# A change to a kernel

A Trainium2 kernel in raw Bass. Each change is traced through the code before it is run; then its result is given, and at the end why.

## The inputs

From the reference program:

~~~python
D_MODEL = 1024
BATCH = 1
SEQ = 512
DEPTH = 2
GRID_W = 64
CTX_LEN = 256
INNER = 2 * D_MODEL
NA_HEADS = 16
NA_DIM = D_MODEL // NA_HEADS
NA_WIDTH = NA_HEADS * NA_DIM
NA_WIN_H = 8
NA_WIN_W = 16
ML_HEADS = 4
ML_DIM = D_MODEL // ML_HEADS
ML_WIDTH = ML_HEADS * ML_DIM
ML_CHUNK = 64
HG_HEADS = 16
HG_KDIM = 128
HG_VDIM = INNER // HG_HEADS
HG_KW = HG_HEADS * HG_KDIM
HG_VW = HG_HEADS * HG_VDIM
HG_CHUNK = 32
ROPE_BASE = 10000.0
EPS = 1e-6
N_AB = (DEPTH + 1) // 2
N_C = DEPTH // 2
AB_SIZES = (NA_WIDTH,) * 4 + (ML_WIDTH,) * 5 + (4 * ML_HEADS,)
C_SIZES = (HG_KW, HG_KW, HG_KW, HG_VW, HG_VW)
AB_IN = sum(AB_SIZES)
C_IN = sum(C_SIZES)
F32 = jnp.float32
DEPTH_2 = 1
CONV_WIDTH = 512
CONV_K = 3
N_HEADS = 8
HEAD_DIM = 64
ATTN_WIDTH = N_HEADS * HEAD_DIM
Q_BLOCK = 128
N_GROUPS = 4
EXPERTS_PER_GROUP = 8
N_EXPERTS = N_GROUPS * EXPERTS_PER_GROUP
TOP_K_IN_GROUP = 2
D_EXPERT = 256
IN_COLS = 3 * CONV_WIDTH + 3 * ATTN_WIDTH + N_HEADS + 2 * D_MODEL
def setup_inputs(seed=0):
    out = dict(first_inputs(seed))
    for name, value in second_inputs(seed + 1).items():
        if name != "x":
            out[name + "_2"] = value
    return out
def setup_inputs(seed=0):
    import zlib
    import numpy as np
    out = dict(_drawn_inputs(seed))
    spreads = {}
    factors = {'q_norm_a': 8.0,
     'k_norm_a': 8.0,
     'rpb_a': 25.435,
     'h_norm_b': 6.044,
     'lb_c': 4.504,
     'h_norm_c': 4.923,
     'norm1_w_2': 5.942,
     'b_forget_2': 37.48,
     'q_norm_w_2': 64.0,
     'k_norm_w_2': 64.0,
     'norm2_w_2': 28.477,
     'b_router_group_2': 59.367,
     'b_router_expert_2': 64.0}
    for name, (base, spread) in spreads.items():
        noise = np.random.default_rng([zlib.crc32(name.encode()), seed]).standard_normal(out[name].shape)
        drawn = base * np.exp(spread * noise) if base else spread * noise
        out[name] = jnp.asarray(drawn.astype(out[name].dtype))
    for name, factor in factors.items():
        out[name] = (out[name] * factor).astype(out[name].dtype)
    return out
~~~

## The kernel

This version passes the check below. Parts that the changes do not touch are left out, as marked.

~~~python
from contextlib import ExitStack
from itertools import islice
import numpy as np
import concourse.bass as bass
from concourse import mybir
F32 = mybir.dt.float32
I32 = mybir.dt.int32
U32 = mybir.dt.uint32
ALU = mybir.AluOpType
ACT = mybir.ActivationFunctionType
AX_X = mybir.AxisListType.X
P = 128
D = 1024
KD = D // P
SEQ, CTX = 512, 256
# ... lines 16 to 93 left out
def stage_attention_a(nc, a, k, yT):
# ... lines 95 to 103 left out
    with Stage(nc, "na") as s:
# ... lines 105 to 119 left out
        m_near, m_ctx, nm, sums, rinv = (s.sb(n, [P, NT, 2]) for n in ("m_near", "m_ctx", "nm", "sums", "rinv"))
# ... lines 121 to 125 left out
        NCH, CG, GATE = 512, 32, 2 * KD
# ... lines 127 to 139 left out
        w_in = [s.sem(f"w_in{u}") for u in range(2)]
# ... lines 141 to 178 left out
        with nc.Block() as block:
            @block.sync
            def _(sp):
                src = a["w_in_ab"][0].rearrange("(k p) n -> p k n", p=P)
                def load(g):
                    i, c = g
                    for seg in range(4):
                        sp.dma_start(w[c % 2][:, :, seg, :], src[:, :, bass.ds(i * (2 * P) + (c * P + seg * D), P)])\
                            .then_inc(w_in[c % 2], 16)
# ... lines 188 to 236 left out
            def _(pe):
                def project(g, j, half):
                    if half == 0:
                        if j == 0 and g is not OPENING:
                            pe.wait_ge(w_in[g[1] % 2], g[0] * 64 + (g[1] + 1) // 2 * 64)
# ... lines 242 to 258 left out
                def project_z(g, part):
                    if part == 0:
                        out, c0, n, src = scores[2][:, 0:CTX], SEQ, CTX, k["hT"]
                    else:
                        out, c0, n, src = proj[:, :], 0, SEQ, h_cols
                        pe.wait_ge(proj_free, at(g, 7, 7))
                    for kk in range(KD):
                        mm = pe.matmul(out, w[g[1] % 2][:, kk, 3, :], src[:, kk, c0:c0 + n], start=kk == 0, stop=kk == KD - 1)
# ... lines 267 to 314 left out
                def turn(g, last=False):
                    u = g[1] % 2
                    nxt = following(g)
                    def score(t):
# ... lines 319 to 324 left out
                        for ctx in range(2):
                            for h in range(2):
# ... lines 327 to 330 left out
                                elif near(t):
                                    c = 0
                                    for s0, s1 in KINDS[t][1]:
                                        n, k0 = (s1 - s0) * HALF, (t - 1) * P + s0 * HALF
# ... lines 335 to 388 left out
            def _(act):
# ... lines 390 to 439 left out
                def turn(g, last=False):
                    nxt = following(g)
                    def exps(t):
                        nw = near(t)
                        act.wait_ge(max_ready, at(g, NT, t + 1))
                        for h in range(2):
# ... lines 446 to 448 left out
                            ex = act.activation(p[t % 2][:, h, nw:nw + CTX], scores[2 + h][:, 0:CTX], ACT.Exp,
                                                bias=nm[:, t, h:h + 1], accum_out=sums[:, t, h:h + 1])
# ... lines 451 to 511 left out
            def _(dve):
# ... lines 513 to 529 left out
                def make_bias(g):
                    dve.wait_ge(u_flipped, at(g, 2, 2))
                    for h in range(2):
                        table = scores[h][:, 0:384].rearrange("p (a s c) -> p s a c", a=GRID_H, s=6)
                        for t in (0, 1, 3):
                            first, halves = KINDS[t]
                            for s0, s1 in halves:
                                to = slice(first, first + (s1 - s0) * HALF)
                                ad = dve.tensor_tensor(
                                    bias[:, h, to].rearrange("p (s a c) -> p s a c", s=s1 - s0, a=GRID_H), table[:, s0:s1],
                                    mask[:, to].rearrange("p (s a c) -> p s a c", s=s1 - s0, a=GRID_H), ALU.add)
# ... lines 541 to 552 left out
                def turn(g, last=False):
# ... lines 554 to 571 left out
                    def scale(t):
                        nw = near(t)
                        dve.wait_ge(exp_ready, at(g, NT, t + 1))
                        if nw:
                            dve.tensor_tensor(sums[:, t, :], sums[:, t, :], sums_near[:, t, :], ALU.add)
                            dve.drain()
                        dve.reciprocal(rinv[:, t, :], sums[:, t, :])
# ... lines 579 to 623 left out
def stage_mlstm(nc, a, k, yT):
# ... lines 625 to 632 left out
    NCH, CG = 512, 32
# ... lines 634 to 642 left out
    with Stage(nc, "ml") as s:
# ... lines 644 to 681 left out
        w_in = [s.sem(f"w_in{c}") for c in range(3)]
# ... lines 683 to 689 left out
        (zeroed, gates_ready, g_ready, ln_ready, a_ready, bm_ready, em_ready, rows_ready, rows_turned, cols_ready) = (
            s.sem(n) for n in ("zeroed", "gates_ready", "g_ready", "ln_ready", "a_ready", "bm_ready", "em_ready",
# ... lines 692 to 710 left out
        with nc.Block() as block:
            @block.sync
            def _(sp):
                src = a["w_in_ab"][0].rearrange("(k p) n -> p k n", p=P)
                def load(i, c):
                    for n, x in enumerate(SECTIONS[c]):
                        part = src[:, :, i * DH + x * D:i * DH + x * D + DH]
                        if c == 2:
                            for q in range(2):
                                sp.dma_start(w_oz[q][:, :, n * DH:(n + 1) * DH], part[:, q * KD // 2:(q + 1) * KD // 2, :])\
                                    .then_inc(w_in[c], 16)
                        else:
                            sp.dma_start(w[c][:, :, n * DH:(n + 1) * DH], part).then_inc(w_in[c], 16)
# ... lines 724 to 770 left out
            def _(pe):
# ... lines 772 to 781 left out
                def project(i, c, j):
# ... lines 783 to 787 left out
                    if j == 0 and loads_of(i, c):
                        pe.wait_ge(w_in[c], 16 * loads(c) * loads_of(i, c))
# ... lines 790 to 821 left out
                def score(i, n):
# ... lines 823 to 827 left out
                    for c0 in range(0, keys_of(n) * P, 512):
                        c1 = min(c0 + 512, keys_of(n) * P)
                        for b in range(KB):
                            mm = pe.matmul(s_ps[:, c0:c1], qT[i % 2][:, b, n * P:(n + 1) * P], kT[i % 2][:, b, c0:c1],
# ... lines 832 to 865 left out
                tr.then_inc(gates_ready, 1)
# ... lines 867 to 897 left out
            def _(act):
# ... lines 899 to 932 left out
                def decays(i, n):
# ... lines 934 to 938 left out
                    for d, ranges in enumerate(([fwd_range(n)], bwd_ranges(n))):
                        bias = k["m_cols"][:, n, d, i:i + 1]
                        for lo, hi in ranges:
                            for c0, c1, src in ((lo, min(hi, n * P), ab[d]),
                                                (max(lo, n * P), min(hi, (n + 1) * P), abd[d]),
                                                (max(lo, (n + 1) * P), hi, ab[d])):
                                if c0 < c1:
                                    act.activation(e[n % 2][d][:, c0:c1], src[:, c0:c1], ACT.Exp, bias=bias)
# ... lines 947 to 1046 left out
            def _(dve):
# ... lines 1048 to 1051 left out
                def rotate(i, j):
# ... lines 1053 to 1060 left out
                    for x in range(2):
# ... lines 1062 to 1067 left out
                        for r, op in enumerate((ALU.subtract, ALU.add)):
# ... lines 1069 to 1132 left out
                dve.wait_ge(gates_ready, 1)
# ... lines 1134 to 1141 left out
                dve.scalar_tensor_tensor(out=t1, in0=g, scalar=0.0, in1=t0, op0=ALU.min, op1=ALU.subtract)
# ... lines 1143 to 1150 left out
                dve.tensor_tensor(r_lf, r_i, b_sum, ALU.subtract)
# ... lines 1152 to 1203 left out
def stage_gla(nc, a, k, yT):
# ... lines 1205 to 1210 left out
    with Stage(nc, "gla") as s:
# ... lines 1212 to 1237 left out
        KH = KD // 2
        early, late = slice(0, HALF_TOK), slice(HALF_TOK, NTOK)
        h11, h12, h21, h22 = (k["hT"][:, c0:c0 + KH, to] for c0 in (0, KH) for to in (early, late))
        t1, t2, t3, t4 = (k["xs"][:, :, :].rearrange("p t d -> p (t d)")[:, n * KH * HALF_TOK:(n + 1) * KH * HALF_TOK]
                          .rearrange("p (c n) -> p c n", c=KH) for n in range(4))
        w11, w21, w12, w22 = (wf[:, c0:c0 + KH, x, :] for c0 in (0, KH) for x in range(2))
        sums = [spare_columns(k, 8 + 2 * n, 2).rearrange("p s (t c) -> p s t c", t=2) for n in range(4)]
        s1, s2, s3, s4 = ((lambda c, x=x: x[:, c // 2, c % 2, :]) for x in sums)
        lat = k["hT"][:, :, :].rearrange("p k (s n) -> p k s n", s=2)[:, :, :, 0:SEQ // 2]
        M1, M6, M2, M5, M7, M3, M4 = range(7)
        PRODUCTS = {M1: (0, lambda c: w11[:, c, :], h11), M6: (1, s2, t2), M2: (0, lambda c: w12[:, c, :], h21),
                    M5: (2, s1, t1), M7: (1, s3, t3), M3: (2, s4, h22), M4: (1, lambda c: w22[:, c, :], t4)}
# ... lines 1250 to 1256 left out
        m1_stored, sums_ready, turned_in, u2_ready, u3_ready, c22_ready, c12_ready, c21_ready = (s.sem(n) for n in (
            "m1_stored", "sums_ready", "turned_in", "u2_ready", "u3_ready", "c22_ready", "c12_ready", "c21_ready"))
# ... lines 1259 to 1283 left out
        with nc.Block() as block:
# ... lines 1285 to 1322 left out
            def _(pe):
                def project_f(h, m):
                    if m == M1 and h is not OPENING:
                        pe.wait_ge(wf_in, at(h, 32, 0))
                    if m == M6:
                        pe.wait_ge(sums_ready, at(h, 1, 1))
# ... lines 1329 to 1338 left out
                    for c in range(KH):
                        mm = pe.matmul(f_ps[b], left(c), right[:, c, :], start=m in OPENS and c == 0, stop=c == KH - 1,
# ... lines 1341 to 1371 left out
                cols = [k["modT"][:, c0:c0 + KD, n] for c0, n in ((MOD_L1 + 16, 0), (MOD_B2 + 16, 2), (MOD_B2 + 24, 2),
# ... lines 1373 to 1606 left out
            def _(pool):
# ... lines 1608 to 1614 left out
                def add_weights():
                    pool.tensor_tensor(sums[0], grid(w21), grid(w22), ALU.add)
                    pool.tensor_tensor(sums[2], grid(w11), grid(w21), ALU.subtract)
                    pool.drain()
                    pool.tensor_tensor(sums[1], sums[0], grid(w11), ALU.subtract)
                    pool.drain()
                    pool.tensor_tensor(sums[3], grid(w12), sums[1], ALU.subtract)
                    pool.drain().then_inc(sums_ready, 1)
# ... lines 1623 to 1632 left out
            def _(dve):
# ... lines 1634 to 1637 left out
                dve.tensor_tensor(t1, h12, h11, ALU.subtract)
                dve.drain()
                dve.tensor_tensor(t2, h22, t1, ALU.subtract)
                dve.tensor_tensor(t3, h22, h12, ALU.subtract)
                dve.drain()
                dve.tensor_tensor(t4, h21, t2, ALU.subtract)
# ... lines 1644 to 1802 left out
def stage_router(nc, a, k, o):
# ... lines 1804 to 1806 left out
    with Stage(nc, "router") as s:
# ... lines 1808 to 1831 left out
        with nc.Block() as block:
# ... lines 1833 to 1851 left out
            def _(dve):
# ... lines 1853 to 1870 left out
                dve.tensor_tensor(ex_g[:, :, :], lg[:, :, :], bc(mg, NG), ALU.subtract).then_inc(group_ready, 1)
# ... lines 1872 to 1887 left out
                dve.tensor_tensor(dv[:, :], v2[:, :], v1[:, :], ALU.subtract).then_inc(diff_ready, 1)
# ... lines 1889 to 1919 left out
                dve.tensor_tensor(base[:, :], upto[:, :], blocks[:, :], ALU.subtract)
# ... lines 1921 to 1926 left out
                dve.tensor_tensor(base[:, :], base[:, :], e64, ALU.subtract)
# ... lines 1928 to 1946 left out
                dve.tensor_tensor(at_pair[:, :, :], ge[:, :, 0:PAIRS], ge[:, :, 1:PAIRS + 1], ALU.subtract)
# ... lines 1948 to 1970 left out
        s.iota, s.before, s.table = s.sb("iota", [P, 8]), s.sb("before", [P, P]), s.sb("table", [P, 210])
# ... lines 1972 to 1982 left out
def stage_experts(nc, a, k, o, weights):
    FC = DE // P
    KH = KD // 2
    order = pair_order()
    with Stage(nc, "moe") as s:
# ... lines 1988 to 2004 left out
        with nc.Block() as block:
# ... lines 2006 to 2056 left out
            def _(pe):
                def turn_x(n):
# ... lines 2059 to 2063 left out
                    for c in range(KD):
                        tr = pe.transpose(x_ps[c // KH][:, c % KH * P:c % KH * P + P], columns[:, c, :], k["ident"][:, :])
# ... lines 2066 to 2091 left out
                for n in range(PAIRS):
# ... lines 2093 to 2103 left out
                    for c in range(KD):
                        if c == KH and n >= 1:
# ... lines 2106 to 2174 left out
PAIRS = MAIN + SPARE
# ... lines 2176 to 2217 left out
def stage_local(nc, a, k, yaT, ybT, spare, f_rows):
    HD, PAIRS, CH = 64, 4, 512 // P
    OFF = [0, 1, 3, 6]
    PACK = 10 * P
    COLUMN = {"x": 0, "b": 512, "c": 1024}
# ... lines 2223 to 2225 left out
    with Stage(nc, "loc") as s:
# ... lines 2227 to 2238 left out
        m, nm, sums, rinv = (s.sb(n, [P, PAIRS * LT, 2]) for n in ("m", "nm", "sums", "rinv"))
        flat = spare.rearrange("p c n -> p (c n)")
        g, t0, t1, cum, ones = (flat[0:8, n * SEQ:(n + 1) * SEQ] for n in range(5))
        c, s0, s1 = (flat[:, n * SEQ:(n + 1) * SEQ] for n in (5, 6, 4))
# ... lines 2243 to 2246 left out
        w_in, wc_in = [s.sem(f"w_in{x}") for x in range(2)], [s.sem(f"wc_in{x}") for x in range(3)]
# ... lines 2248 to 2268 left out
        with nc.Block() as block:
            @block.sync
            def _(sp):
                src = a["w_in_2"][0].rearrange("(k p) n -> p k n", p=P)
                def load_pair(i):
                    if i >= 2:
                        sp.wait_ge(proj_ready, place["qkv", i - 2, LT - 1] + 1)
                    for x in range(3):
                        c0 = 1536 + x * 512 + i * P
                        sp.dma_start(w[i % 2][:, :, x, :], src[:, :, c0:c0 + P]).then_inc(w_in[i % 2], 16)
                def load_conv(n):
# ... lines 2280 to 2282 left out
                    c0 = COLUMN[x] + chunk * P
                    sp.dma_start(wc[n % 3][:, :, :], src[:, :, c0:c0 + P]).then_inc(wc_in[n % 3], 16)
# ... lines 2285 to 2320 left out
            def _(pe):
# ... lines 2322 to 2339 left out
                def project(run):
# ... lines 2341 to 2344 left out
                    if kind == "qkv":
                        if j == 0:
                            pe.wait_ge(w_in[i % 2], 48 * (i // 2 + 1))
# ... lines 2348 to 2406 left out
            def _(act):
# ... lines 2408 to 2431 left out
                def exps(i, t):
                    x = i * LT + t
                    act.wait_ge(max_ready, x + 1)
                    for h in range(2):
                        ex = act.activation(p[:, h, 0:n_keys(t)], sc[:, h, 0:n_keys(t)], ACT.Exp, bias=nm[:, x, h:h + 1],
                                            accum_out=sums[:, x, h:h + 1])
# ... lines 2438 to 2480 left out
            def _(dve):
# ... lines 2482 to 2495 left out
                def take(run):
# ... lines 2497 to 2500 left out
                    elif j == "x":
# ... lines 2502 to 2507 left out
                        dve.scalar_tensor_tensor(out=s1, in0=u[:, 1:SEQ + 1], scalar=tap(i, 1), in1=s0, op0=ALU.mult, op1=ALU.add)
                        dve.drain()
                        dve.scalar_tensor_tensor(out=s0, in0=u[:, 2:SEQ + 2], scalar=tap(i, 2), in1=s1, op0=ALU.mult, op1=ALU.add)
# ... lines 2511 to 2525 left out
                def scale(i, t):
                    x = i * LT + t
                    dve.wait_ge(exp_ready, x + 1)
                    dve.reciprocal(rinv[:, x, :], sums[:, x, :])
# ... lines 2530 to 2549 left out
                dve.tensor_tensor(g, t0, t1, ALU.subtract)
# ... lines 2551 to 2565 left out
def stage_output_norm(nc, a, k, name, lhs, w_dram, chunks, tiles, gates, norms, home, ahead, hosted=None, reload=(),
                      places=tuple(range(NT)), keep=None):
    NCH, CG = 512, 32
    KH, NJ = KD // 2, len(tiles)
    PIECES = [2, 3, *range(4, chunks + 1, 2)]
# ... lines 2571 to 2577 left out
    with Stage(nc, name) as s:
        w = s.sb("w", [P, chunks - 2, D])
        gate, t = s.sb("gate", [P, len(gates), D]), [s.sb(f"t{u}", [P, D]) for u in range(2)]
        aw = [s.sb(f"aw{u}", [P, KH, NCH]) for u in range(3)]
# ... lines 2582 to 2586 left out
        w_in = {c: s.sem(f"w_in{c}") for c in PIECES[:-1]}
# ... lines 2588 to 2595 left out
        with nc.Block() as block:
            @block.sync
            def _(sp):
                src = w_dram.rearrange("(k p) n -> p k n", p=P)
                for c0, c1 in zip(PIECES, PIECES[1:]):
                    sp.dma_start(w[:, c0 - 2:c1 - 2, :], src[:, c0:c1, :]).then_inc(w_in[c0], 16)
# ... lines 2602 to 2605 left out
                for n, b in enumerate(blocks):
                    ada, c0 = a["w_ada_2"][0].rearrange("(k p) n -> p k n", p=P), (b - 12) * NCH
                    for q in range(2):
# ... lines 2609 to 2611 left out
                        sp.dma_start(aw[m % 3][:, :, :], ada[:, q * KH:(q + 1) * KH, c0:c0 + NCH]).then_inc(aw_in[m % 3], 16)
# ... lines 2613 to 2618 left out
            def _(pe):
# ... lines 2620 to 2622 left out
                def turn_xn(x):
# ... lines 2624 to 2627 left out
                    for b in range(KD):
                        tr = pe.transpose(tr_ps[b // KH][:, b % KH * P:(b % KH + 1) * P], t[x % 2][:, b * P:(b + 1) * P],
# ... lines 2630 to 2638 left out
                def modulations(n):
# ... lines 2640 to 2643 left out
                    for q in range(2):
                        m = 2 * n + q
                        pe.wait_ge(aw_in[m % 3], 16 * (m // 3 + 1))
                        for g in range(KH):
                            mm = pe.matmul(ada_ps[g * CG:(g + 1) * CG, :], lhs_c[:, q * KH + g, :], aw[m % 3][:, g, :],
# ... lines 2649 to 2654 left out
                for c in range(2, chunks):
                    if c in w_in:
                        pe.wait_ge(w_in[c], 16)
# ... lines 2658 to 2680 left out
            def _(act):
# ... lines 2682 to 2693 left out
                def modulate(x):
# ... lines 2695 to 2697 left out
                    for b in range(KH, KD):
                        src = tr_ps[1][:, (b - KH) * P:(b - KH + 1) * P]
# ... lines 2700 to 2734 left out
            def _(dve):
# ... lines 2736 to 2761 left out
                def modulate(x):
                    g, to = group_of(norms, tiles[x]), slice(places[tiles[x]] * P, (places[tiles[x]] + 1) * P)
                    mod, v = norms[g][3:]
                    for b in range(KH):
# ... lines 2766 to 2803 left out
def stage_start(nc, a, k):
    NCH, CG, NB = 512, 32, 4
    KH = KD // 2
    ORDER = (1, 0)
    nw, mod = ROW["norm_w"], MOD_L0
    with Stage(nc, "start") as s:
# ... lines 2810 to 2822 left out
        x_in, w_in = [s.sem(f"x_in{n}") for n in range(3)], [s.sem(f"w_in{n}") for n in range(NB)]
# ... lines 2824 to 2830 left out
        with nc.Block() as block:
            @block.sync
            def _(sp):
# ... lines 2834 to 2838 left out
                for n in range(NB):
                    b = 2 * ORDER[n // 2] + n % 2
                    sp.dma_start(w[n // 2][:, :, n % 2 * NCH:(n % 2 + 1) * NCH], src[:, :, b * NCH:(b + 1) * NCH])\
                        .then_inc(w_in[n], 16)
# ... lines 2843 to 2855 left out
            def _(pe):
                def turn_xn(t):
# ... lines 2858 to 2861 left out
                    for b in range(KD):
                        tr = pe.transpose(tr_ps[t % 2][b // KH][:, b % KH * P:(b % KH + 1) * P], xn[t % 2][:, b * P:(b + 1) * P],
                                          k["ident"][:, :])
                    tr.then_inc(turned, 1)
                def products(n):
                    pe.wait_ge(w_in[n], 16)
# ... lines 2868 to 2892 left out
            def _(act):
# ... lines 2894 to 2905 left out
                def store(t):
                    act.wait_ge(turned, t + 1)
                    act.activation(k["hT"][:, KH:KD, t * P:(t + 1) * P], tr_ps[t % 2][1][:, :].rearrange("p (b c) -> p b c", b=KH),
# ... lines 2909 to 2941 left out
            def _(dve):
# ... lines 2943 to 2950 left out
                def store(t):
                    dve.wait_ge(turned, t + 1)
                    dve.tensor_copy(k["hT"][:, 0:KH, t * P:(t + 1) * P], tr_ps[t % 2][0][:, :].rearrange("p (b c) -> p b c", b=KH))\
# ... lines 2954 to 2990 left out
                dve.tensor_tensor(lb_t[:, 0, :], lb[:, 0:16], lb_t[:, 2, :], ALU.subtract)
                dve.tensor_tensor(lb_t[:, 1, :], lb[:, 16:32], lb_t[:, 2, :], ALU.subtract)
# ... lines 2993 to 3022 left out
def stage_merge_out(nc, a, k, yaT, ybT, mergedT, o):
    KH, KQ = KD // 2, 4
    NL = 4 + NE
    with Stage(nc, "mo") as s:
        room = o.second
        wg, wo = ([x, y] for x, y in zip(merge_home(k), (room[:, 0:2048].rearrange("p (x k c) -> p x k c", x=2, k=KD),
                                                         room[:, 2048:3072].rearrange("p (x k c) -> p x k c", x=2, k=KQ))))
        NH = SEQ // 2
        e = [room[:, c0:c0 + 1024].rearrange("p (x c) -> p x c", x=4) for c0 in (6144, 11264)]
        m = room[:, 8192:9216].rearrange("p (x c) -> p x c", x=2)
        sums = [[room[:, c0 + x * 512:c0 + (x + 1) * 512].rearrange("p (k c) -> p k c", k=KH) for x in range(4)]
                for c0 in (3072, 9216)]
        h11, h12, h21, h22 = (k["hT"][:, c0:c0 + KH, to * NH:(to + 1) * NH] for c0 in (0, KH) for to in range(2))
# ... lines 3036 to 3050 left out
        w_in, w2_in, rows_in = [s.sem(f"w_in{n}") for n in range(2)], s.sem("w2_in"), s.sem("rows_in")
        m1_stored, sums_ready, turned_in, c11_ready, u2_ready, u3_ready, c22_ready, c12_ready, c21_ready = (
            s.sem(n) for n in ("m1_stored", "sums_ready", "turned_in", "c11_ready", "u2_ready", "u3_ready", "c22_ready",
                               "c12_ready", "c21_ready"))
        (gates_ready, pairs_ready, sig_ready, e_read, merged, products_ready, taken,
         added, squares_ready, means_ready, rstd_ready, h_ready, turned, stored_act, stored_dve, logits_ready,
         rows_saved) = (s.sem(n) for n in (
             "gates_ready", "pairs_ready", "sig_ready", "e_read", "merged",
             "products_ready", "taken", "added", "squares_ready", "means_ready", "rstd_ready", "h_ready", "turned",
             "stored_act", "stored_dve", "logits_ready", "rows_saved"))
        with nc.Block() as block:
            @block.sync
            def _(sp):
                src = a["w_in_2"][0].rearrange("(k p) n -> p k n", p=P)
                outs = [a[n][0].rearrange("(k p) n -> p k n", p=P) for n in ("w_out_conv_2", "w_out_attn_2")]
                def load(n):
                    if n >= 2:
                        sp.wait_ge(gates_ready, 7 * (n - 1))
                        sp.wait_ge(pairs_ready, 2 * (n - 1))
                    for x in range(2):
                        sp.dma_start(wg[n % 2][:, x, :, :], src[:, :, 3080 + x * D + n * P:3080 + x * D + (n + 1) * P])\
                            .then_inc(w_in[n % 2], 16)
                    for x in range(2):
                        sp.dma_start(wo[n % 2][:, x, :, :], outs[x][:, :, n * P:(n + 1) * P]).then_inc(w_in[n % 2], 16)
# ... lines 3075 to 3079 left out
                for src_r, c0, n in (("w_router_group_2", 0, 4), ("w_router_expert_2", 4, NE)):
                    sp.dma_start(o.w_route[:, :, c0:c0 + n], a[src_r][0].rearrange("(k p) n -> p k n", p=P))\
                        .then_inc(o.tables_in, 16)
                for src_r, c0, n in (("b_router_group_2", 0, 4), ("b_router_expert_2", 4, NE)):
                    sp.dma_start(o.b_route[:, c0:c0 + n], a[src_r].to_broadcast([P, n])).then_inc(o.tables_in, 16)
# ... lines 3085 to 3096 left out
            def _(pe):
# ... lines 3098 to 3100 left out
                def turn_h(x):
# ... lines 3102 to 3105 left out
                    for b in range(KD):
                        tr = pe.transpose(tr_ps[b // KH][:, b % KH * P:(b % KH + 1) * P], t[x % 2][:, b * P:(b + 1) * P],
# ... lines 3108 to 3116 left out
                def gate_product(n, m):
                    u = n % 2
                    s1, s2, s3, s4 = sums[u]
                    bank, left, right = {M1: (0, wg[u][:, 0, 0:KH, :], h11), M2: (0, wg[u][:, 0, KH:KD, :], h21),
                                         M6: (1, s2, t2), M5: (2, s1, t1), M7: (1, s3, t3), M3: (2, s4, h22),
                                         M4: (1, wg[u][:, 1, KH:KD, :], t4)}[m]
# ... lines 3123 to 3130 left out
                    if m == M6:
                        pe.wait_ge(turned_in, 1)
                        pe.wait_ge(sums_ready, n + 1)
# ... lines 3134 to 3137 left out
                    if m == M4:
                        pe.wait_ge(u3_ready, n + 1)
                    for c in range(KH):
                        mm = pe.matmul(acc[bank], left[:, c, :], right[:, c, :], start=m in OPENS and c == 0,
                                       stop=c == KH - 1, skip_group_check=m not in OPENS)
                    mm.then_inc(gates_ready, 1)
                def pair_product(n, x):
                    u, yy = n % 2, (yaT, ybT)[x]
                    if n >= 2:
                        pe.wait_ge(merged, n - 1)
                    for kk in range(KQ):
                        mm = pe.matmul(ps[u][2 + x][:, :], wo[u][:, x, kk, :], yy[:, kk, 0:SEQ], start=kk == 0,
                                       stop=kk == KQ - 1)
                    mm.then_inc(pairs_ready, 1)
                for n in range(KD):
                    if n >= 1:
                        pe.wait_ge(w_in[n % 2], 64 * ((n + 1) // 2))
                    for m in order(n):
                        if m in ("a", "b"):
                            pair_product(n, "ab".index(m))
                        else:
                            gate_product(n, m)
                pe.wait_ge(w2_in, 16)
                pe.wait_ge(merged, KD - 1)
                for c in range(KD):
                    if c == KD - 1:
                        pe.wait_ge(merged, KD)
                    for h in range(2):
                        mm = product(0, h, c)
                        if c == KD - 1:
                            mm.then_inc(products_ready, 1)
                pe.wait_ge(o.tables_in, 16 * 7)
                for x in range(1, LT):
                    for h in range(2):
                        if x >= 2:
                            pe.wait_ge(taken, 2 * (x - 2) + h + 1)
                        for c in range(KD):
                            mm = product(x, h, c)
                        mm.then_inc(products_ready, 1)
                        if h == 0:
                            turn_h(x - 1)
                    logits(x - 1)
                turn_h(LT - 1)
                logits(LT - 1)
            @block.scalar
            def _(act):
                def square(x, h):
                    act.wait_ge(added, 2 * x + h + 1)
                    act.activation(t[x % 2][:, h * 512:(h + 1) * 512], k["xs"][:, x, h * 512:(h + 1) * 512], ACT.Square,
                                   accum_out=ss[:, x, h:h + 1])
                    act.drain().then_inc(squares_ready, 1)
                def store(x):
                    act.wait_ge(h_ready, x + 1)
                    act.dma_start(k["xn_rows"][x * P:(x + 1) * P, :], t[x % 2][:, :]).then_inc(rows_saved, 16)
                    act.wait_ge(turned, x + 1)
                    act.activation(k["hT"][:, 0:KH, x * P:(x + 1) * P], tr_ps[0][:, :].rearrange("p (b c) -> p b c", b=KH),
                                   ACT.Copy).then_inc(stored_act, 1)
                for n in range(KD):
                    g = e[n % 2]
                    act.wait_ge(gates_ready, made(n, M1))
                    if n >= 2:
                        act.wait_ge(e_read, n - 1)
                    act.activation(g[:, 2, :], acc[0], ACT.Copy).then_inc(m1_stored, 1)
                    act.wait_ge(gates_ready, made(n, M2))
                    act.activation(g[:, 0, :], acc[0], ACT.Exp, scale=-1.0).then_inc(c11_ready, 1)
                    act.wait_ge(c12_ready, n + 1)
                    act.wait_ge(c22_ready, n + 1)
                    act.wait_ge(c21_ready, n + 1)
                    act.activation(g[:, 1:4, :], g[:, 1:4, :], ACT.Exp, scale=-1.0)
                    act.drain()
                    act.activation(g[:, :, :], g[:, :, :], ACT.Ln, bias=1.0)
                    act.drain()
                    act.activation(g[:, :, :], g[:, :, :], ACT.Exp, scale=-1.0).then_inc(sig_ready, 1)
                for x in range(LT):
                    for h in range(2):
                        square(x, h)
                        if h == 0 and x >= 1:
                            store(x - 1)
                store(LT - 1)
                act.wait_ge(rows_saved, 16 * LT)
# ... lines 3218 to 3243 stand in the diff
                    dve.wait_ge(gates_ready, made(n, M6))
                    dve.tensor_tensor(g[:, 1, :], b, g[:, 2, :], ALU.add).then_inc(u2_ready, 1)
                    dve.wait_ge(gates_ready, made(n, M7))
                    dve.tensor_tensor(g[:, 3, :], b, g[:, 2, :], ALU.add).then_inc(u3_ready, 1)
                    dve.drain()
                    dve.tensor_tensor(g[:, 3, :], c, g[:, 3, :], ALU.add).then_inc(c22_ready, 1)
                    dve.wait_ge(gates_ready, made(n, M3))
                    dve.tensor_tensor(g[:, 1, :], c, g[:, 1, :], ALU.add).then_inc(c12_ready, 1)
                    dve.wait_ge(gates_ready, made(n, M4))
                    dve.tensor_tensor(g[:, 2, :], b, g[:, 2, :], ALU.add).then_inc(c21_ready, 1)
                def add(x, h):
                    at = slice(h * 512, (h + 1) * 512)
                    dve.wait_ge(products_ready, 2 * x + h + 1)
                    if x >= 2 and h == 0:
                        dve.wait_ge(turned, x - 1)
                        dve.wait_ge(rows_saved, 16 * (x - 1))
                    dve.tensor_tensor(t[x % 2][:, at], o_ps[x % 2][h][:, :], row[0][:, at], ALU.mult).then_inc(taken, 1)
                    dve.drain()
                    dve.tensor_tensor(k["xs"][:, x, at], k["xs"][:, x, at], t[x % 2][:, at], ALU.add).then_inc(added, 1)
                def rows(x):
                    dve.wait_ge(squares_ready, 2 * x + 2)
                    dve.tensor_tensor(ms[:, x:x + 1], ss[:, x, 0:1], ss[:, x, 1:2], ALU.add)
                    dve.drain()
                    dve.tensor_scalar(ms[:, x:x + 1], ms[:, x:x + 1], 1.0 / D, EPS, ALU.mult, ALU.add).then_inc(means_ready, 1)
                    dve.wait_ge(rstd_ready, x + 1)
                    dve.scalar_tensor_tensor(out=t[x % 2][:, :], in0=k["xs"][:, x, :], scalar=rstd[:, x:x + 1], in1=row[1][:, :],
                                             op0=ALU.mult, op1=ALU.mult)
                    dve.drain()
                    dve.tensor_tensor(t[x % 2][:, :], t[x % 2][:, :], row[2][:, :], ALU.add).then_inc(h_ready, 1)
                def store(x):
                    dve.wait_ge(turned, x + 1)
                    dve.tensor_copy(k["hT"][:, KH:KD, x * P:(x + 1) * P], tr_ps[1][:, :].rearrange("p (b c) -> p b c", b=KH))\
                        .then_inc(stored_dve, 1)
                def take_logits(x):
                    dve.wait_ge(logits_ready, x + 1)
                    dve.tensor_tensor(o.lg[:, x, :], lg_ps[:, x * 64:x * 64 + 4], o.b_route[:, 0:4], ALU.add)
                    dve.tensor_tensor(o.le[:, x, :, :].rearrange("p g e -> p (g e)"), lg_ps[:, x * 64 + 4:x * 64 + NL],
                                      o.b_route[:, 4:NL], ALU.add)
                dve.tensor_tensor(t1, h12, h11, ALU.subtract)
                dve.drain()
                dve.tensor_tensor(t2, h22, t1, ALU.subtract)
                dve.tensor_tensor(t3, h22, h12, ALU.subtract)
# ... lines 3286 to 3293 stand in the diff
                        up = dve.tensor_tensor(m[:, x, :], ps[n % 2][2 + x][:, :],
                                               e[n % 2][:, 2 * x:2 * x + 2, :].rearrange("p s c -> p (s c)"), ALU.mult)
                    up.then_inc(e_read, 1)
                    dve.drain()
                    dve.tensor_tensor(mergedT[:, n, 0:SEQ], m[:, 0, :], m[:, 1, :], ALU.add).then_inc(merged, 1)
                dve.wait_ge(o.tables_in, 16 * 7)
                dve.wait_ge(rows_in, 16 * 4)
                for x in range(LT):
                    for h in range(2):
                        add(x, h)
                        if h == 0 and x >= 1:
                            store(x - 1)
                    rows(x)
                    if x >= 1:
                        take_logits(x - 1)
                store(LT - 1)
                take_logits(LT - 1)
def stages(nc, a, k):
    y_tile = lambda c, j: k["yT"][:, c, j * P:(j + 1) * P]
    wide = lambda name, c0, n: a[name][0].rearrange("(k p) n -> p k n", p=P)[:, :, c0:c0 + n]
    return [
        lambda: stage_start(nc, a, k),
        lambda: stage_attention_a(nc, a, k, k["yT"]),
        lambda: stage_mlstm(nc, a, k, k["yT"]),
        lambda: stage_output_norm(nc, a, k, "out_a", y_tile, a["w_out_ab"][0], INNER // P, range(NT),
                                  [(GATE_L0, 0, LT), (GATE_L0_CTX, LT, CT)],
                                  [(0, LT, ROW["norm_w"] + KD, MOD_L1, 0), (LT, CT, ROW["norm_w"] + KD, MOD_L1, 1)],
                                  lambda c, h: out_a_half(k, c, h), [(first_f(k)[:, :, x, :], wide("w_in_c", (1 + x) * INNER, P), True) for x in range(2)],
                                  {(1, 1, 0): 12, (1, 1, 8): 13, (2, 0, 0): 14, (2, 0, 8): 15, (2, 1, 0): 16, (2, 1, 8): 17,
                                   (3, 0, 8): 18, (3, 1, 8): 19, (4, 0, 8): 20, (4, 1, 8): 21, (5, 0, 8): 22, (5, 1, 0): 23},
                                  [(k["xs"][:, 0:LT, :], a["x"][0].rearrange("(t p) d -> p t d", p=P)),
                                   (k["xs"][:, LT:NT, :], a["ctx"][0].rearrange("(t p) d -> p t d", p=P))],
                                  GLA_TILE, k["x_rows"]),
        lambda: stage_gla(nc, a, k, k["yT"]),
        lambda: stage_output_norm(nc, a, k, "out_c", y_tile, a["w_out_c"][0], INNER // P, range(LT),
                                  [(GATE_L1, 0, LT)], [(0, LT, ROW["norm1_w_2"], MOD_B2, 2)],
                                  lambda c, h: out_c_home(k, c, h),
                                  [(forget_home(k)[0], wide("w_in_2", 3072, 8), False),
                                   (forget_home(k)[1], a["b_forget_2"].rearrange("a n -> n a"), False)],
                                  reload=[(k["xs"][:, 0:LT, :], k["x_rows"].rearrange("(t p) d -> p t d", p=P))]),
        lambda: stage_local(nc, a, k, k["yT"][:, 0:4, :], k["yT"][:, 4:8, :], k["yT"][:, 8:16, :], k["f_rows"]),
        lambda: stage_moe(nc, a, k),
    ]
def constants():
    f = np.float32
    c = {"ident": np.eye(P, dtype=f), "flip": np.zeros((P, P), f)}
    half = COLS // 2
    for r in range(GRID_H):
        for ci in range(COLS):
            c["flip"][(GRID_H - 1 - r) * COLS + COLS - 1 - ci, (ci // half * GRID_H + r) * half + ci % half] = 1
    col = np.arange(GRID_W)
    start = np.clip(col - WIN_W // 2, 0, GRID_W - WIN_W)
    kinds = []
    for t, halves in ((0, (2, 3, 4, 5)), (1, (2, 3, 4, 1)), (3, (0, 1, 2, 3))):
        m = np.zeros((2, GRID_H, half, len(halves), GRID_H, half), f)
        for ci in range(COLS):
            q = COLS * t + ci
            for n, x in enumerate(halves):
                kc = COLS * (t - 1) + half * x + np.arange(half)
                ok = (kc >= start[q]) & (kc < start[q] + WIN_W)
                m[ci // half, :, ci % half, n, :, ~ok] = NEG
        kinds.append(m.reshape(P, -1))
    c["na_mask"] = np.concatenate(kinds, axis=1)
    freqs = (f(10000.0) ** (-np.arange(64, dtype=f) / f(64))).astype(f)
    t = np.arange(SEQ)
    ang = np.stack([(t // GRID_W).astype(f)[:, None] * freqs, (t % GRID_W).astype(f)[:, None] * freqs], axis=1)
    tiles = ang.reshape(LT, P, 2, 64).transpose(1, 0, 2, 3)
    c["rope_cos"] = np.cos(tiles).astype(f)
    c["rope_sin"] = np.sin(tiles).astype(f)
    i = np.arange(P)
    c["tri"] = np.stack([np.where(i[None] > i[:, None], NEG, 0), np.where(i[None] < i[:, None], NEG, 0)], axis=1).astype(f)
    d = i[:, None] ^ i[None]
    c["level_masks"] = np.stack([(d >= w) & (d < 2 * w) for w in HG_LEVELS if w < P], axis=1).astype(np.int32)
    c["causal"] = np.concatenate([np.where(np.arange((n + 1) * P)[None] > n * P + i[:, None], NEG, 0)
                                  for n in range(LT)], axis=1).astype(f)
    c["before"] = (i[:, None] < i[None]).astype(f)
    one = np.ones((P, 1), f)
    codes = np.arange(2 * LT)[None] * P + i[:, None] - NO_CODE
    c["route_table"] = np.concatenate([one * np.arange(P), one * np.arange(PAIRS + 1) * P, codes, one * np.arange(NE) * CAP,
                                       one * np.arange(2 * SPARE), i[:, None]], axis=1).astype(f)
# ... lines 3374 to 3419 left out
~~~

## The check

Each version is built for the chip and then run in the instruction-level simulator with its race detector on. The run must end, and the outputs must be finite and agree with the reference within bounds. A version can fail by a data race, a semaphore race, a deadlock, NaN or inf, wrong values, a read of memory that it has not written, or a refusal by the build. The simulator fills memory that was never written with NaN and refuses most reads of bytes that still belong to an earlier tile.

## Change 1, to the kernel above

~~~diff
--- before.py
+++ after.py
@@ -3218,26 +3218,27 @@
             @block.gpsimd
             def _(pool):
                 pool.memset(half[:, :], -0.5)
-                for n in range(KD):
-                    u = n % 2
-                    s1, s2, s3, s4 = sums[u]
-                    w11, w12, w21, w22 = (wg[u][:, x, c0:c0 + KH, :] for x in range(2) for c0 in (0, KH))
-                    if n >= 1:
-                        pool.wait_ge(w_in[u], 64 * ((n + 1) // 2))
-                    if n >= 2:
-                        pool.wait_ge(gates_ready, 7 * (n - 1))
-                    pool.tensor_tensor(s1, w21, w22, ALU.add)
-                    pool.tensor_tensor(s3, w11, w21, ALU.subtract)
-                    pool.drain()
-                    pool.tensor_tensor(s2, s1, w11, ALU.subtract)
-                    pool.drain()
-                    pool.tensor_tensor(s4, w12, s2, ALU.subtract)
-                    pool.drain().then_inc(sums_ready, 1)
+                pool.drain()
                 for x in range(LT):
                     pool.wait_ge(means_ready, x + 1)
                     pool.tensor_tensor(rstd[:, x:x + 1], ms[:, x:x + 1], half[:, :], ALU.pow).then_inc(rstd_ready, 1)
             @block.vector
             def _(dve):
+                def weight_sums(n):
+                    u = n % 2
+                    s1, s2, s3, s4 = sums[u]
+                    w11, w12, w21, w22 = (wg[u][:, x, c0:c0 + KH, :] for x in range(2) for c0 in (0, KH))
+                    if n >= 1:
+                        dve.wait_ge(w_in[u], 64 * ((n + 1) // 2))
+                    if n >= 2:
+                        dve.wait_ge(gates_ready, 7 * (n - 1))
+                    dve.tensor_tensor(s1, w21, w22, ALU.add)
+                    dve.tensor_tensor(s3, w11, w21, ALU.subtract)
+                    dve.drain()
+                    dve.tensor_tensor(s2, s1, w11, ALU.subtract)
+                    dve.drain()
+                    dve.tensor_tensor(s4, w12, s2, ALU.subtract)
+                    dve.drain().then_inc(sums_ready, 1)
                 def gate_sums(n):
                     g, (_, b, c) = e[n % 2], acc
                     dve.wait_ge(m1_stored, n + 1)
@@ -3286,8 +3287,11 @@
                 dve.drain()
                 dve.tensor_tensor(t4, h21, t2, ALU.subtract)
                 dve.drain().then_inc(turned_in, 1)
+                weight_sums(0)
                 for n in range(KD):
                     gate_sums(n)
+                    if n + 1 < KD:
+                        weight_sums(n + 1)
                     dve.wait_ge(sig_ready, n + 1)
                     dve.wait_ge(pairs_ready, 2 * n + 2)
                     for x in range(2):
~~~

### Trace

1. Diff by hunk.
 - Hunk 1, gpsimd: the `for n in range(KD)` loop is removed, with its waits on `w_in[u]` and `gates_ready`, its four `tensor_tensor` into `sums[u]`, and its `sums_ready` increment. `pool.drain()` is added between `pool.memset(half[:, :], -0.5)` and the `rstd` loop.
 - Hunk 1, vector: a new function `weight_sums(n)` holds the same body on `dve`.
 - Hunk 2, vector: `weight_sums(0)` is called after the `turned_in` increment. `weight_sums(n + 1)` is called between `gate_sums(n)` and `dve.wait_ge(sig_ready, n + 1)` for n+1 < 8.
 - No shape, buffer, PSUM bank or DMA changes.

2. Pool remainder. The `ALU.pow` reads `half`, written by the memset on the same engine. Formerly the drains inside the loop stood between them; is the read still ordered? The new `pool.drain()` follows the memset and precedes the first pow. The Trainium skill says drain waits for the engine to go fully idle, so all cores have written `half`. `ms` arrives behind `means_ready >= x+1`, and each trip uses its own column of `rstd`. Pool now stalls at `means_ready` from the start, but no printed line needs Pool before that.

3. Operands of `weight_sums`. `s1..s4` are `[P, 4, 128]` views of `room`; `w11..w22` are `wg[u][:, x, c0:c0 + KH, :]`, also `[P, 4, 128]`. The comprehension runs x outer and c0 inner: w11=(0,0), w12=(0,4), w21=(1,0), w22=(1,4). PE uses `wg[u][:, 0, KH:KD, :]` for M2 and `wg[u][:, 1, KH:KD, :]` for M4, so the naming agrees. Both inputs begin at partition 0, so the quadrant hang of the Vector page does not apply. No PSUM operand occurs, and add and subtract are plain fp32. Names `wg`, `sums`, `w_in`, `KH` are in the enclosing function; `u`, `s1` and the rest are local.

4. Order inside `weight_sums`. s1 and s3 are written, drain; s2 reads s1, drain; s4 reads s2, drain with `sums_ready` +1. Each read of a result on the same engine has a drain ahead of it. At the call after `gate_sums(n)`, the last instruction in flight writes `g[:, 2, :]` in `e`. Is there overlap? `e` occupies columns 6144–7168 and 11264–12288; `sums` occupies 3072–5120 and 9216–11264; `m` occupies 8192–9216. All are disjoint.

5. Do the weights exist when DVE reads them? For n=0 there is no wait. The only printed wait of PE, too, is under `if n >= 1`, and the counts show load 0 is not on `w_in[0]` in this stage: for n=2 the target is 64*((3)//2) = 64 on `w_in[0]`, and `load(2)` posts four increments of 16, or 64. For n=1, `w_in[1] >= 64`; n=3, 128; n=6, `w_in[0] >= 192` after loads 2, 4, 6; n=7, `w_in[1] >= 256` after loads 1, 3, 5, 7. Each value is the full count, so every byte has landed. The block-0 weights come from before this stage, on lines left out; the body read them at its start on Pool without a wait, and PE reads them likewise.

6. Could a wait on `w_in` be met by mixed increments? `load(3)` on `w_in[1]` waits for `gates_ready >= 14`. Block 1's M6 waits `sums_ready >= 2`, which DVE posts after its wait for `w_in[1] >= 64`. So load 3 is ordered after that wait. The general case is the same: load n+2 needs 7(n+1) gate products, M6 of n among them, hence `weight_sums(n)` complete. The same chain protects `wg[u]` from being overwritten while DVE reads it.

7. Are the old sums free? `weight_sums(n+1)` with n+1=2 rewrites `sums[0]`, read by block 0's M6, M5, M7, M3. It waits `gates_ready >= 7*(2-1) = 7`, which is every product of block 0. For n+1=7 it waits 42, that is, blocks 0 to 5; block 5 was the last reader of `sums[1]`. The Trainium skill states that matmuls complete in program order, so the increment on the last matmul covers its group.

8. Deadlock at the start. DVE writes t1..t4, posts `turned_in`, and then runs `weight_sums(0)` with no wait. PE's M6 of block 0 needs `turned_in >= 1` and `sums_ready >= 1`; both are posted before DVE enters `gate_sums(0)`, whose first wait is `m1_stored >= 1`. Placing `weight_sums(0)` after `gate_sums(0)` would have closed a cycle; here it stands before.

9. Deadlock in the middle, n=3. `gate_sums(3)` needs the products of block 3 up to M4. PE's M6(3) needs `sums_ready >= 4`, posted by `weight_sums(3)` in DVE trip 2. Pair products of block 3, wherever `order(3)` puts them, need `merged >= 2`; DVE finished trips 0 to 2, so `merged` reaches 3. ACT block 3 needs `e_read >= 2`, likewise posted.
 Next `weight_sums(4)` waits `w_in[0] >= 128`, that is `load(4)`, which needs `gates_ready >= 21` and `pairs_ready >= 6`. DVE already passed `pairs_ready >= 2*2+2 = 6` in trip 2, and 21 is implied by `gate_sums(3)` having seen M4(3). Its own wait for 7*3 = 21 is met too. Then `sig_ready >= 4` needs c22, c12 and c21 of block 3, all posted by `gate_sums(3)` earlier. No cycle arises.

10. Ends of the loop. In trip 0 `weight_sums(1)` waits for `w_in[1] >= 64`; `load(1)` has no wait in its body. In trip 6 `weight_sums(7)` posts `sums_ready` 8; M6(7) asks 8. In trip 7 the guard skips the call. The total of eight increments equals the old total. The SP lines that call `load` are left out; PE itself waits for the same loads before each block, in the same order.

11. Could delaying the DVE merge starve PE? PE's `pair_product(n+1)` asks `merged >= n`, posted at the end of trip n-1, before `gate_sums(n)`. PE can reach M6(n+1) while DVE is still in trip n, and `weight_sums(n+1)` is posted ahead of the `sig_ready` and `pairs_ready` waits. Nothing in it waits for block n+1's products.

12. Other overlap: t1..t4 are built on lines left out. Formerly Pool wrote `sums[0]` beside DVE's writes of t1..t4 with no order between them; now one queue does both, which is strictly more ordered. `sums_ready` keeps a single incrementing engine.

13. Weighing. The riskiest new access is DVE's rewrite of `sums[u]` and read of `wg[u]` from inside the gate loop, closed by `dve.wait_ge(gates_ready, 7 * (n - 1))`, by the full `w_in` count, and by PE's `sums_ready` wait ahead of M6. The riskiest wait is `w_in` for block n+1, whose load depends only on facts DVE has passed. The arithmetic is the same. The version is forecast to pass.

Verdict before the run: it passes the check (chance of passing: 94 in 100).

### Result

The version passed the check. It also gave the right result on a Trainium2 chip.

## Why change 1 passed

A near version failed with a data race:

~~~text
RaceCondition: Single-core race (core 0)
READ(mo_half) without proper synchronization with prior op WRITE(mo_half) which is Pool instruction #290, but this READ is only synchronized with Pool instructions through #289.
Prior Instruction I-18568 :  PL Memset out=[dt.float32@mo_half_set:[[1, 128], [1, 1]]] mode=Const constant=3204448256 
Current Instruction I-18570 :  PL TensorTensor wait:S[mo_means_ready]>=1 out=[dt.float32@mo_rstd_set:[[4, 128], [1, 1]]] in=[dt.float32@mo_ms_set:[[4, 128], [1, 1]], dt.float32@mo_half_set:[[1, 128], [1, 1]]] op=AluOpType.pow  update:S[mo_rstd_ready]++1
~~~

From that version to this one:

~~~diff
--- before.py
+++ after.py
@@ -3219,4 +3219,5 @@
             def _(pool):
                 pool.memset(half[:, :], -0.5)
+                pool.drain()
                 for x in range(LT):
                     pool.wait_ge(means_ready, x + 1)
~~~

The place that the near version breaks is a pair the change leaves in place: Pool writes `half` with `pool.memset(half[:, :], -0.5)` and later reads it in the `ALU.pow`. In the kernel before the change, the block loop stood between them and its `pool.drain()` calls, the last carrying `sums_ready`, ordered the two. Moving that loop to `dve` takes those drains away. `means_ready` comes from DVE and says nothing about the memset. The added `pool.drain()` replaces the lost order; the PSUM page says drain waits for the engine to go fully idle.

The near version differs by that one line. Its message names the pair: memset #290 on `mo_half`, constant 3204448256, the fp32 bits of -0.5, and the pow that waits for `mo_means_ready` but is synchronized only through #289. The deciding rule is the message's: a read needs synchronization with an earlier write even on one engine. The near version on a chip is not run.

The moved sums keep their drains, the full `w_in` counts, `gates_ready` before a `sums` buffer is reused, and `sums_ready` ahead of PE's M6. `weight_sums(0)` precedes `gate_sums(0)`, and `weight_sums(n + 1)` waits only for a `gates_ready` count that DVE's earlier progress already implies and for a load whose own waits that progress meets.

The trace in hindsight. The forecast was right. Step 2 decided it: it saw that the removed loop had supplied the drains and closed the `half` read with the new `pool.drain()`. Steps 6 to 9 close the buffer reuse and deadlock risks. Recounted against the code: 64, 128, 192 and 256 on `w_in`; 7, 14, 21 and 42 on `gates_ready`; `pairs_ready` 6; and the `room` columns all agree. Step 13 ranks the `sums` and `wg` accesses as riskiest, while the near run shows that the `half` pair is one that a single missing line breaks. Step 5 rests on left-out lines for the block-0 weights, step 9 on the unseen `order(3)`, and step 10 on unseen `load` calls; the pass settles these for the simulator, and the correct chip result agrees.

To carry over. When a block of work is moved off an engine, list the drains that leave with it and check whether any remaining write and read on that engine, such as a constant's memset and its later use, were ordered only by them. A wait on another engine's semaphore does not replace such a drain unless that engine's increment is itself ordered after the write's completion.
